# A change to a kernel

A Trainium2 kernel in Tile. Each change is traced through the code before it is run; then its result is given, and at the end why.

## The inputs

From the reference program:

~~~python
D_MODEL = 1024
BATCH = 1
SEQ = 1024
DEPTH = 1
DEC_BATCH = 1
DEC_SEQ = 1024
PAST_LEN = 128
N_MEM = 256
DA_HEADS = 4
DA_DH = D_MODEL // 16
DA_DV = 2 * DA_DH
DA_W = DA_HEADS * DA_DV
CV_W = D_MODEL // 4
CONV_K = 3
MX_HEADS = 4
MX_DH = D_MODEL // 16
MX_W = MX_HEADS * MX_DH
MIX_W = DA_W + CV_W + MX_W
QK_W = 2 * DA_HEADS * DA_DH
SPLITS = (QK_W, QK_W, DA_W, DA_W, CV_W, CV_W, CV_W, CV_W, MX_W, MX_W)
IN_W = sum(SPLITS)
ROPE_THETA = 500000.0
ROT_DIM = DA_DH // 4
Q_BLOCK = 128
ALPHA = (2 * DEPTH) ** 0.25
BETA = (8 * DEPTH) ** -0.25
LN_EPS = 1e-5
kernel_name = "hybrid_diffattn_shortconv_memxattn_encoder"
_first_inputs = setup_inputs
_narrow_inputs = setup_inputs
~~~

The reference program's inputs, by name, type and shape:

~~~text
x_prompt: float32 [1, 1024, 1024]
x_sample: float32 [1, 1024, 1024]
mem_prompt: float32 [1, 256, 1024]
mem_sample: float32 [1, 256, 1024]
in_ln_g: float32 [1024]
in_ln_b: float32 [1024]
w_in: float32 [1, 1024, 3584]
w_mem_kv: float32 [1, 1024, 512]
lam_q1: float32 [1, 64]
lam_k1: float32 [1, 64]
lam_q2: float32 [1, 64]
lam_k2: float32 [1, 64]
subln_g: float32 [1, 128]
conv_w: float32 [1, 3, 256]
w_o: float32 [1, 1024, 1024]
ln_g: float32 [1, 1024]
ln_b: float32 [1, 1024]
~~~

## The kernel

This version passes the check below. Parts that the changes do not touch are left out, as marked.

~~~python
import heapq
import math
from contextlib import ExitStack
import numpy as np
import concourse.bass as bass
import concourse.tile as tile
from concourse import mybir
from concourse.masks import make_identity
from concourse._compat import with_exitstack
F32 = mybir.dt.float32
F32R = mybir.dt.float32r
AF = mybir.ActivationFunctionType
ALU = mybir.AluOpType
AX = mybir.AxisListType
PSUM = bass.MemoryType.PSUM
DRAM = bass.MemoryType.DRAM
P = 128
D = 1024
S = 1024
HS = 512
KB = D // P
H = 4
DH = 64
NMEM = 256
ROT = 16
THETA = 500000.0
ALPHA = 2.0 ** 0.25
EPS = 1e-5
LAM_INIT = 0.8 - 0.6 * math.exp(0.0)
QSCALE = DH ** -0.5
Q0, K0, V0, G0 = 0, 512, 1024, 1536
CB, CC, CH, CG = 2048, 2304, 2560, 2816
QM, GM = 3072, 3328
MKV = 3584
SETS = (("A", 1), ("B", 1), ("N", 6), ("V", 4), ("G", 4), ("CB", 2), ("CC", 2), ("CH", 2), ("CG", 2),
        ("QM", 2), ("GM", 2), ("MK", 2), ("MV", 2))
TILE = {}
# ... lines 38 to 40 left out
NT = len(TILE)
def column_order():
    hc = np.arange(8)[:, None] * DH
    tiles = []
# ... lines 45 to 53 left out
def rope_tables():
# ... lines 55 to 57 left out
    for i, f in enumerate((np.cos, np.sin)):
        t = f(ang).astype(np.float32).T
        full = np.tile(t, (16, 1))
# ... lines 61 to 64 left out
class Flow:
    def __init__(self):
        self.t, self.n, self.due = 0.0, 0, []
    def pe(self, ns):
        self.t += ns
        while self.due and self.due[0][0] <= self.t:
            heapq.heappop(self.due)[2]()
    def after(self, ns, fn):
        done = []
        def once():
            if not done:
                done.append(True)
                fn()
        self.n += 1
        heapq.heappush(self.due, (self.t + ns, self.n, once))
        return once
    def flush(self):
        while self.due:
            self.t = max(self.t, self.due[0][0])
            heapq.heappop(self.due)[2]()
@with_exitstack
def encoder(ctx, tc, x0, x1, xt1, memt, wt, wo, cols, lam4, rope, ln_rows, y0, y1):
    nc = tc.nc
    X, Y = (x0, x1), (y0, y1)
    fl = Flow()
    after = fl.after
    ctx.enter_context(tc.manual_schedule())
    pool = ctx.enter_context(tc.tile_pool(name="sb", bufs=1))
    dram = ctx.enter_context(tc.tile_pool(name="dr", bufs=1, space=DRAM))
    psS = ctx.enter_context(tc.tile_pool(name="psS", bufs=2, space=PSUM))
    psF = ctx.enter_context(tc.tile_pool(name="psF", bufs=2, space=PSUM))
    psT = ctx.enter_context(tc.tile_pool(name="psT", bufs=1, space=PSUM))
    psO = ctx.enter_context(tc.tile_pool(name="psO", bufs=1, space=PSUM))
    BUFS = dict(wraw=2, wh=2, wl=2, raw=2, kst=3, qraw=2, qd=3, vh=2, vl=2, e0=7, e1=2, th=2, tl=2,
                ev=4, gt=2, og=2, sq=1, rb=1, xt=2, cu=1, cy=1, cs=1, small=16)
    def sb(shape, dt, tag, name):
        return pool.tile(shape, dt, tag=tag, name=name, bufs=BUFS.get(tag, 1))
    dma = nc.sync.dma_start
    V, G, A, T = nc.vector, nc.gpsimd, nc.scalar, nc.tensor
    def hi_of(out, x, scale=1.0):
        G.tensor_scalar(out, x, scale, 1.0, op0=ALU.mult, op1=ALU.mult)
    def lo_of(out, x, hi, eng=None):
        (eng or V).tensor_tensor(out, x, hi.bitcast(F32), op=ALU.subtract)
    def flat(t, offset, ap):
        return bass.AP(tensor=t.tensor, offset=t.offset + offset, ap=ap)
    const = {}
    def constants():
        ident = const["ident"] = pool.tile([P, P], F32, name="ident")
        make_identity(nc, ident)
        ones = const["ones"] = pool.tile([P, 1], F32, name="ones")
        G.memset(ones, 1.0)
        mhalf = const["mhalf"] = pool.tile([P, 8], F32, name="mhalf")
        G.memset(mhalf, -0.5)
        ccol = const["ccol"] = pool.tile([P, 32], F32, name="ccol")
        dma(ccol, cols)
        lamt = const["lamt"] = sb([P, 4, DH], F32, "rb", "lamt")
        dma(lamt, flat(lam4, 0, [[0, P], [DH, 4], [1, DH]]))
    def small_constants():
        ccol, lamt = const["ccol"], const["lamt"]
        gain = const["gain"] = pool.tile([P, 1], F32, name="gain")
        V.tensor_scalar(gain, ccol[:, 22:23], 0.5 * (1.0 - LAM_INIT), None, op0=ALU.mult)
        cwh = const["cwh"] = pool.tile([P, 2, 3], F32, name="cwh")
        V.tensor_scalar(cwh, ccol[:, 16:22].rearrange("p (j k) -> p j k", j=2), 0.5, None, op0=ALU.mult)
        lpr = sb([P, 2, DH], F32, "sq", "lpr")
        V.tensor_tensor(lpr[:, 0], lamt[:, 0], lamt[:, 1], op=ALU.mult)
        V.tensor_tensor(lpr[:, 1], lamt[:, 2], lamt[:, 3], op=ALU.mult)
        ls = pool.tile([P, 2], F32, name="ls")
        V.reduce_sum(ls, lpr, axis=AX.X)
        le = pool.tile([P, 2], F32, name="le")
        A.activation(le, ls, AF.Exp)
        lam = const["lam"] = pool.tile([P, 1], F32, name="lam")
        V.tensor_scalar(lam, le[:, 0:1], le[:, 1:2], LAM_INIT, op0=ALU.subtract, op1=ALU.add)
    def dt_(shape, name):
        return dram.tile(shape, F32, name=name)
# ... lines 139 to 146 left out
    stats = [pool.tile([P, 8, 2], F32, name=f"st{g}") for g in range(2)]
    hT = {}
    def new_hT(half):
        for k in range(KB):
            for n in "hl":
                hT[n, k, half] = sb([P, HS], F32R, f"{n}{k}_{half}", f"hT{n}{k}_{half}")
    def row_stats(g, t, xt):
        st = stats[g]
        bs = sb([P, 2, 6], F32, "small", "bs")
        for j in range(2):
            V.bn_stats(bs[:, j, :], xt[:, j * HS:(j + 1) * HS])
        mv = sb([P, 2], F32, "small", "mv")
        V.bn_aggr(mv, bs)
        ve = sb([P, 1], F32, "small", "ve")
        G.tensor_scalar(ve, mv[:, 1:2], 1.0, EPS, op0=ALU.mult, op1=ALU.add)
        G.tensor_tensor(st[:, t, 1:2], ve, const["mhalf"][:, 0:1], op=ALU.pow)
        G.tensor_scalar(st[:, t, 0:1], mv[:, 0:1], -1.0, 1.0, op0=ALU.mult, op1=ALU.mult)
    def load_x():
        xs = []
        for t in range(8):
            x = sb([P, D], F32, "e0", "x")
            dma(x, X[0][t * P:(t + 1) * P, :])
            xs.append(x)
            if t == 3:
                weights_load(("A", 0))
                weights_load(("B", 0))
            yield xs
    def norm_tile(t, x):
        row_stats(0, t, x)
        st = stats[0]
        V.tensor_scalar(x, x, st[:, t, 0:1], st[:, t, 1:2], op0=ALU.add, op1=ALU.mult)
    def norm_transpose(half, xs):
        gcol, bcol = const["ccol"][:, 0:8], const["ccol"][:, 8:16]
        new_hT(half)
        for kb in range(KB):
            pt = psF.tile([P, HS], F32, tag="f", name="pt")
            for i in range(4):
                T.transpose(pt[:, i * P:(i + 1) * P], xs[4 * half + i][:, kb * P:(kb + 1) * P], const["ident"])
            hf = sb([P, HS], F32, "ev", "hf")
            A.activation(hf, pt, AF.Identity, bias=bcol[:, kb:kb + 1], scale=gcol[:, kb:kb + 1])
            hi_of(hT["h", kb, half], hf)
            lo_of(hT["l", kb, half], hf, hT["h", kb, half])
    def stats_step(t):
        x = sb([P, D], F32, "raw", "xs")
        dma(x, X[1][t * P:(t + 1) * P, :])
        def run():
            row_stats(1, t, x)
            if t == 7:
                for i in range(2):
                    after(2000, lambda i=i: dma(flat(st_d, i * S, [[1, P], [P, 8]]), stats[1][:, :, i]))
        after(5000, run)
    def second_norm(half, gap):
        gcol, bcol = const["ccol"][:, 0:8], const["ccol"][:, 8:16]
        rows = sb([P, 2, HS], F32, "cu" if half else "cy", "strow")
        dma(rows, flat(st_d, half * HS, [[0, P], [S, 2], [1, HS]]))
        new_hT(half)
        c = slice(half * HS, half * HS + HS)
        def step(kb):
            x = sb([P, HS], F32, "xt", "xt")
            dma(x, xt1[kb * P:(kb + 1) * P, c])
            hi, lo = hT["h", kb, half], hT["l", kb, half]
            after(2300, lambda: V.tensor_tensor(x, x, rows[:, 0], op=ALU.add))
            after(3000, lambda: G.tensor_tensor(x, x, rows[:, 1], op=ALU.mult))
            after(4100, lambda: A.activation(x, x, AF.Identity, bias=bcol[:, kb:kb + 1], scale=gcol[:, kb:kb + 1]))
            after(4800, lambda: hi_of(hi, x))
            after(5400, lambda: lo_of(lo, x, hi))
        for kb in range(KB):
            after(kb * gap, lambda kb=kb: step(kb))
    raws, split = {}, {}
    def weights_load(key):
        if key not in raws:
            raw = sb([P, D], F32, "wraw", "wraw")
            dma(raw, wt[TILE[key]])
            raws[key] = raw
    def weights_split(key):
        if key not in split:
            weights_load(key)
            raw = raws.pop(key)
            wh = sb([P, D], F32R, "wh", "wh")
            wl = sb([P, D], F32R, "wl", "wl")
            hi_of(wh, raw)
            lo_of(wl, raw, wh, G)
            split[key] = wh, wl
    class Fillers:
        def __init__(self, items):
            self.items = items
            self.i = self.k = 0
            self.tiles = [(it[0], it[1]) if it[0] != "do" else None for it in items]
        def done(self):
            return self.i >= len(self.items)
        def ahead(self, i):
            out = []
            for key in self.tiles[i:]:
                if key is not None and (not out or out[-1] != key):
                    out.append(key)
                if len(out) == 3:
                    break
            return out
        def step(self):
            while not self.done() and self.items[self.i][0] == "do":
                self.items[self.i][1]()
                self.i += 1
            if self.done():
                return False
            name, j, g, half = self.items[self.i]
            key = (name, j)
            if self.k == 0:
                keys = self.ahead(self.i)
                for old in [o for o in split if o not in keys[:2]]:
                    del split[old]
                for n in keys[:2]:
                    weights_split(n)
                if len(keys) > 2:
                    weights_load(keys[2])
                self.ps = psF.tile([P, HS], F32, tag="f", name=f"p{name}")
            wh, wl = split[key]
            kb, ps = self.k, self.ps
            k = slice(kb * P, (kb + 1) * P)
            if name in ("MK", "MV"):
                hh, hl = memh[kb][:, 0], memh[kb][:, 1]
            else:
                hh, hl = hT["h", kb, half], hT["l", kb, half]
            T.matmul(ps, wh[:, k], hh, start=kb == 0, stop=False)
            T.matmul(ps, wh[:, k], hl, start=False, stop=False)
            T.matmul(ps, wl[:, k], hh, start=False, stop=kb == KB - 1)
            self.k += 1
            if self.k == KB:
                self.i += 1
                self.k = 0
                EVAC[name](ps, j, g, half)
            fl.pe(650)
            return True
        def left(self):
            return sum(KB for it in self.items[self.i:] if it[0] != "do") - self.k
    def store(dst, src, ns=1500):
        after(ns, lambda: dma(dst, src))
    rot = {}
    def evac_a(ps, j, g, half):
        cs = sb([P, 2, HS], F32, "cs", "cs")
        dma(cs, rope[half])
        t = [sb([P, HS], F32, "ev", f"rt{i}") for i in range(2)]
        V.tensor_tensor(t[0], ps, cs[:, 0], op=ALU.mult)
        V.tensor_tensor(t[1], ps, cs[:, 1], op=ALU.mult)
        rot["a"] = cs, t
    def evac_b(ps, j, g, half):
        cs, t = rot["a"]
        u = [sb([P, HS], F32, "ev", f"ru{i}") for i in range(2)]
        V.tensor_tensor(u[0], ps, cs[:, 1], op=ALU.mult)
# ... lines 295 to 300 left out
        s = sb([P, HS], F32, "ev", "qks")
        A.activation(s, ps, AF.Copy, scale=QSCALE if j < 3 else 1.0)
# ... lines 303 to 309 left out
    def evac_v(ps, j, g, half):
        s = sb([P, HS], F32, "ev", "vs")
        A.activation(s, ps, AF.Copy)
        if half == 0:
            vhl[g, j] = (sb([P, 8, P], F32R, "vh", "vh"), sb([P, 8, P], F32R, "vl", "vl"))
        vh, vl = (t[:, 4 * half:4 * half + 4, :] for t in vhl[g, j])
        def turn():
            pt = psF.tile([P, 4, P], F32, tag="f", name="pvt")
            for i in range(4):
                T.transpose(pt[:, i, :], s[:, i * P:(i + 1) * P], const["ident"])
            A.activation(vh, pt, AF.Copy)
            lo_of(vl, pt, vh)
        extra.append((fl.t + 2000, turn))
    def silu2(out, ps):
        th = sb([P, HS], F32, "ev", "tanh")
        A.activation(th, ps, AF.Tanh, scale=0.5)
        V.scalar_tensor_tensor(out, th, 1.0, ps, op0=ALU.add, op1=ALU.mult)
    def evac_gate(dst):
        def go(ps, j, g, half):
            s = sb([P, HS], F32, "ev", "gs")
            silu2(s, ps)
            store(dst[g][j, :, half * HS:half * HS + HS], s, 2500)
        return go
    def evac_qm(ps, j, g, half):
        s = sb([P, HS], F32, "ev", "qms")
        A.activation(s, ps, AF.Copy, scale=QSCALE)
        store(qm_d[g][j, :, half * HS:half * HS + HS], s)
    cv = {}
    def evac_cc(ps, j, g, half):
        s = sb([P, HS], F32, "ev", "ccs")
# ... lines 340 to 354 left out
    def evac_cb(ps, j, g, half):
        y = cv["y"][:, half * HS:half * HS + HS]
        V.tensor_tensor(y, ps, y, op=ALU.mult)
    def evac_cg(ps, j, g, half):
        s2 = sb([P, HS], F32, "ev", "s2")
        silu2(s2, ps)
        G.tensor_tensor(s2, s2, cv["y"][:, half * HS:half * HS + HS], op=ALU.mult)
        store(mix_d[g][half][4 + j], s2, 3000)
    memh = []
    def load_mem():
        for kb in range(KB):
            t = sb([P, 2, HS], F32R, "e0" if kb < 7 else "e1", "memh")
            raw = sb([P, HS], F32, "th" if kb % 2 else "tl", "mraw")
            dma(raw, memt[kb])
            hi_of(t[:, 0], raw)
            lo_of(t[:, 1], raw, t[:, 0])
            memh.append(t)
    def evac_mk(ps, j, g, half):
        s = sb([P, HS], F32, "ev", "mks")
        A.activation(s, ps, AF.Copy)
        store(km_d[j], s)
    def evac_mv(ps, j, g, half):
        s = sb([P, HS], F32, "ev", "mvs")
        A.activation(s, ps, AF.Copy)
        def turn():
            pt = psF.tile([P, 4, P], F32, tag="f", name="pmt")
            for i in range(4):
                T.transpose(pt[:, i, :], s[:, i * P:(i + 1) * P], const["ident"])
            o = sb([P, 4, P], F32, "ev", "mvo")
            A.activation(o, pt, AF.Copy)
            store(vm_d.rearrange("t p c -> p t c")[:, :, j * P:(j + 1) * P], o)
        extra.append((fl.t + 2000, turn))
    EVAC = dict(A=evac_a, B=evac_b, N=evac_n, V=evac_v, G=evac_gate(g_d), CB=evac_cb, CC=evac_cc, CH=evac_ch,
                CG=evac_cg, QM=evac_qm, GM=evac_gate(gm_d), MK=evac_mk, MV=evac_mv)
    extra = []
    def run_extra():
        while extra and extra[0][0] <= fl.t:
            extra.pop(0)[1]()
            fl.pe(440)
    class Job:
        def __init__(self, g, h, half):
            self.g, self.h, self.half = g, h, half
            self.mem = h is None
            self.tiles, self.qd, self.k, self.late = [], {}, None, []
        def load_keys(self):
            g, h = self.g, self.h
            if self.mem:
                self.kraw = sb([P, 4, NMEM], F32, "raw", "kmraw")
                for i in range(2):
                    dma(self.kraw[i * DH:(i + 1) * DH],
                        flat(km_d, g * NMEM, [[2 * NMEM, DH], [DH * 2 * NMEM, 4], [1, NMEM]]))
                self.vraw = sb([P, 2, NMEM], F32, "raw", "vmraw")
                dma(self.vraw, vm_d[2 * g:2 * g + 2].rearrange("t p c -> p t c"))
            else:
                self.kraw = []
                for c in range(2):
                    raw = sb([P, S], F32, "raw", "kraw")
                    dma(raw, flat(qk_d[g], (8 + 2 * h + c) * DH * S, [[0, 2], [S, DH], [1, S]]))
                    self.kraw.append(raw)
        def split_keys(self, c):
            if self.mem:
                if c == 0:
                    ks = sb([P, 4, NMEM], F32R, "kst", "kmst")
                    hi_of(ks, self.kraw)
                    lo_of(ks[64:128], self.kraw[64:128], ks[64:128])
                    self.k = [ks]
                else:
                    v = sb([P, 8, 2, DH], F32R, "kst", "vmst")
                    raw = self.vraw.rearrange("p t (h d) -> p (t h) d", d=DH)
                    hi_of(v[:, :, 0, :], raw)
                    lo_of(v[:, :, 1, :], raw, v[:, :, 0, :])
                    self.k.append(v)
            else:
                if c == 0:
                    self.k = []
                ks = sb([P, S], F32R, "kst", "kst")
                hi_of(ks, self.kraw[c])
                lo_of(ks[64:128, :], self.kraw[c][64:128, :], ks[64:128, :])
                self.k.append(ks)
        def load_q(self, i):
            if self.mem:
                raw = sb([P, 4, P], F32, "qraw", "qmraw")
                for r in range(2):
                    dma(raw[r * DH:(r + 1) * DH],
                        flat(qm_d[self.g], self.half * HS + i * P, [[S, DH], [DH * S, 4], [1, P]]))
            else:
                raw = sb([P, HS], F32, "qraw", "qraw")
                dma(raw, flat(qk_d[self.g], (2 * self.h + i) * DH * S + self.half * HS, [[0, 2], [S, DH], [1, HS]]))
            self.qd[i] = raw
        def split_q(self, i):
            raw = self.qd[i]
            qd = sb([P, 2] + list(raw.shape[1:]), F32R, "qd", "qd")
            hi_of(qd[:, 0], raw)
            lo_of(qd[:, 1], raw, qd[:, 0])
            self.qd[i] = qd
        def load_gates(self):
            self.gt = []
            for p in range(2 if self.mem else 1):
                gt = sb([P, HS], F32, "gt", "gt")
                src = gm_d[self.g][p] if self.mem else g_d[self.g][self.h]
                dma(gt, src[:, self.half * HS:self.half * HS + HS])
                self.gt.append(gt)
        def score(self, qt, c):
            ps = psS.tile([P, S], F32, tag="s", name="ps")
# ... lines 459 to 463 left out
                mx = sb([P, 4], F32, "small", "mxm")
                V.tensor_reduce(mx, ps.rearrange("p (h m) -> p h m", h=4), AX.X, ALU.max, negate=True)
                e = sb([P, S], F32, "e0", "em")
                sm = sb([P, 4], F32, "small", "smm")
# ... lines 468 to 470 left out
                r = sb([P, 4], F32, "small", "rm")
# ... lines 472 to 481 left out
                self.sm = sb([P, 2], F32, "small", "sm")
                self.mx = sb([P, 2], F32, "small", "mx")
# ... lines 484 to 493 left out
            if c == 1:
                e = self.e
                r = sb([P, 2], F32, "small", "r")
                def scale():
                    V.reciprocal(r, sm)
                    G.tensor_scalar(e[1], e[1], r[:, 1:2], const["lam"], op0=ALU.mult, op1=ALU.mult)
# ... lines 500 to 504 left out
        def turn(self, u):
            while self.late:
                self.late.pop(0)()
            pt = psT.tile([P, HS], F32, tag="t", name="pt")
            for i in range(4):
                T.transpose(pt[:, i * P:(i + 1) * P], self.tiles[i][:, u * P:(u + 1) * P], const["ident"])
            th = sb([P, HS], F32R, "th", "th")
            A.activation(th, pt, AF.Copy)
            tl = sb([P, HS], F32R, "tl", "tl")
            lo_of(tl, pt, th)
            self.t = th, tl
            fl.pe(440)
        def av(self, u):
            th, tl = self.t
            if self.mem:
                h, kb = u // 2, u % 2
                if kb == 0:
                    self.po = psO.tile([P, HS], F32, tag="o", name="po")
                v = self.k[1][:, kb * 4 + h].rearrange("p s d -> p (s d)")
                T.matmul(self.po, v, th, start=kb == 0, stop=False)
                T.matmul(self.po, v, tl, start=False, stop=kb == 1)
                if kb == 1:
                    self.end_mem(h)
                fl.pe(432)
            else:
                if u == 0:
                    self.po = psO.tile([P, HS], F32, tag="o", name="po")
                vh, vl = vhl[self.g, self.h]
                T.matmul(self.po, vh[:, u, :], th, start=u == 0, stop=False)
                T.matmul(self.po, vl[:, u, :], th, start=False, stop=False)
                T.matmul(self.po, vh[:, u, :], tl, start=False, stop=u == 7)
                fl.pe(648)
                if u == 7:
                    self.end_head()
        def end_mem(self, h):
            po, p, r0 = self.po, h // 2, (h % 2) * DH
            bot = sb([DH, HS], F32, "sq", "bot")
            A.activation(bot, po[DH:P, :], AF.Copy)
            if h % 2 == 0:
                self.og = sb([P, HS], F32, "og", "ogm")
# ... lines 545 to 550 left out
        def end_head(self):
            po = self.po
            self.sq = sb([P, HS], F32, "sq", "sq")
            A.activation(self.sq, po, AF.Square)
            self.og = sb([P, HS], F32, "og", "og")
            V.scalar_tensor_tensor(self.og, po, const["gain"], self.gt[0], op0=ALU.mult, op1=ALU.mult)
        def rms(self):
            if self.mem:
                return
            pr = psO.tile([P, 4], F32, tag="o", name="pr")
            for i in range(4):
                T.matmul(pr[:, i:i + 1], self.sq[:, i * P:(i + 1) * P], const["ones"], start=True, stop=True)
            ms = sb([P, 4], F32, "small", "ms")
            V.tensor_scalar(ms, pr, 1.0 / P, EPS, op0=ALU.mult, op1=ALU.add)
            rs = sb([P, 4], F32, "small", "rs")
            G.tensor_tensor(rs, ms, const["mhalf"][:, 0:4], op=ALU.pow)
            g, h, half, og = self.g, self.h, self.half, self.og
            rd = dram.tile([4, P], F32, name=f"rd{g}_{h}_{half}")
            rb = sb([P, HS], F32, "rb", "rb")
            def back():
                dma(rd.rearrange("i p -> p i"), rs)
                dma(rb, flat(rd, 0, [[0, P], [1, HS]]))
            after(1500, back)
            def fin():
                G.tensor_tensor(og, og, rb, op=ALU.mult)
                store(mix_d[g][half][h], og)
            after(8000, fin)
            fl.pe(100)
    def job_steps(prev, job, nxt):
        out = []
        def add(*fns):
            out.append([f for f in fns if f])
        def pf(fn, *a):
            return (lambda: fn(*a))
        new_head = nxt and not (nxt.g == job.g and nxt.h == job.h)
        for s in range(4):
            if job.mem:
                sc = [[pf(job.score, s, 0)]]
                if s < 3:
                    sc[0].append(pf(job.split_q, s + 1))
                    if s < 2:
                        sc[0].append(pf(job.load_q, s + 2))
            else:
                sc = [[pf(job.score, s, c)] for c in range(2)]
            if s == 1 and nxt and new_head:
                sc[0].append(nxt.load_keys)
            if s == 2 and nxt:
                sc[0].append(pf(nxt.load_q, 0))
                sc[0].append(pf(nxt.load_q, 1))
                if new_head:
                    sc[-1].append(pf(nxt.split_keys, 0))
            if s == 3:
                if nxt:
                    sc[0].append(pf(nxt.split_q, 0))
                    if new_head:
                        sc[-1].append(pf(nxt.split_keys, 1))
                    else:
                        sc[-1].append(lambda: setattr(nxt, "k", job.k))
                    if not nxt.mem:
                        sc[-1].append(pf(nxt.split_q, 1))
            av = lambda u: pf(prev.av, u) if prev else None
            tu = lambda u: pf(prev.turn, u) if prev else None
            if s == 0:
                for x in sc:
                    add(*x)
                add(tu(0))
                add(av(0), tu(1))
                add(av(1))
            elif s == 1:
                add(*sc[0])
                add(tu(2))
                add(*sc[1]) if len(sc) > 1 else None
                add(prev.load_gates if prev else None, av(2), tu(3))
                add(av(3), tu(4))
                add(av(4))
            elif s == 2:
                add(*sc[0])
                add(tu(5))
                add(*sc[1]) if len(sc) > 1 else None
                add(av(5), tu(6))
                add(av(6), tu(7))
                add(av(7))
            else:
                add(*sc[0])
                add(prev.rms if prev else None)
                add(*sc[1]) if len(sc) > 1 else None
        return [x for x in out if x]
    def run(steps, fillers, until):
        total = fillers.left() - sum(KB for it in fillers.items[until:] if it[0] != "do")
        done = 0
        for n, step in enumerate(steps):
            for fn in step:
                fn()
            while done < total * (n + 1) // len(steps):
                fillers.step()
                done += 1
                run_extra()
    W = {}
    def load_wo(n):
        for kb in range(KB):
            raw = sb([P, HS], F32, "ev", "woraw")
            dma(raw, wo[kb * P:(kb + 1) * P, n * HS:(n + 1) * HS])
            wh = sb([P, HS], F32R, f"h{kb}_{n}", f"woh{kb}_{n}")
            hi_of(wh, raw)
            wl = sb([P, HS], F32R, f"l{kb}_{n}", f"wol{kb}_{n}")
            lo_of(wl, raw, wh)
            W[kb, n] = wh, wl
    def load_rows():
        rows = []
        for i, tag in enumerate(("wh", "wl", "wh", "wl")):
            r = sb([P, D], F32, tag, f"lnrow{i}")
            dma(r, flat(ln_rows, i * D, [[0, P], [1, D]]))
            rows.append(r)
        for i in range(2):
            G.tensor_scalar(rows[i], rows[i], ALPHA, 1.0, op0=ALU.mult, op1=ALU.mult)
        W["rows"] = rows
    class Out:
        def __init__(self, g, t):
            self.g, self.t = g, t
        def load(self):
            g, t = self.g, self.t
            self.mr = sb([P, KB, P], F32, "wraw", "mraw")
            dma(self.mr, mix_d[g][t // 4].rearrange("k p c -> p k c")[:, :, (t % 4) * P:(t % 4 + 1) * P])
            self.xt = sb([P, D], F32, "raw", "xr")
            dma(self.xt, X[g][t * P:(t + 1) * P, :])
        def prepare(self):
            self.mh = sb([P, KB, P], F32R, "vh", "mixh")
            hi_of(self.mh, self.mr)
            self.ml = sb([P, KB, P], F32R, "vl", "mixl")
            lo_of(self.ml, self.mr, self.mh)
            xt, st = self.xt, stats[self.g]
            ag, ab = W["rows"][0:2]
            G.tensor_scalar(xt, xt, st[:, self.t, 0:1], st[:, self.t, 1:2], op0=ALU.add, op1=ALU.mult)
            V.tensor_tensor(xt, xt, ag, op=ALU.mult)
            G.tensor_tensor(xt, xt, ab, op=ALU.add)
        def passes(self, n, kb):
            if kb == 0:
                self.ps = psF.tile([P, HS], F32, tag="f", name="pout")
            wh, wl = W[kb, n]
            for ti, (a, b) in enumerate(((self.mh, wh), (self.mh, wl), (self.ml, wh))):
                T.matmul(self.ps, a[:, kb, :], b, start=kb == 0 and ti == 0, stop=kb == KB - 1 and ti == 2)
            if kb == KB - 1:
                c = slice(n * HS, n * HS + HS)
                V.tensor_tensor(self.xt[:, c], self.ps, self.xt[:, c], op=ALU.add)
                if n == 0:
                    self.bs = sb([P, 2, 6], F32, "small", "bso")
                V.bn_stats(self.bs[:, n, :], self.xt[:, c])
                if n == 1:
                    self.finish()
            fl.pe(650)
        def finish(self):
            lg, lb = W["rows"][2:4]
            mv = sb([P, 2], F32, "small", "mvo")
            V.bn_aggr(mv, self.bs)
            ve = sb([P, 1], F32, "small", "veo")
            G.tensor_scalar(ve, mv[:, 1:2], 1.0, EPS, op0=ALU.mult, op1=ALU.add)
            G.tensor_tensor(ve, ve, const["mhalf"][:, 0:1], op=ALU.pow)
            y = sb([P, D], F32, "e0", "yt")
            for n in range(2):
                c = slice(n * HS, n * HS + HS)
                V.scalar_tensor_tensor(y[:, c], self.xt[:, c], mv[:, 0:1], lg[:, c], op0=ALU.subtract, op1=ALU.mult)
            for n in range(2):
                c = slice(n * HS, n * HS + HS)
                V.scalar_tensor_tensor(y[:, c], y[:, c], ve, lb[:, c], op0=ALU.mult, op1=ALU.add)
                dma(Y[self.g][self.t * P:(self.t + 1) * P, c], y[:, c])
    constants()
    xs = []
    for xs in load_x():
        pass
    for t in range(4):
        norm_tile(t, xs[t])
    small_constants()
    norm_transpose(0, xs)
    def items(g, names, halves):
        return [(n.rstrip("0123456789"), int(n.lstrip("ABCGHKMNQV") or 0), g, half)
                for n in names.split() for half in halves]
    def second_half():
        for t in range(4, 8):
            norm_tile(t, xs[t])
        norm_transpose(1, xs)
    first = "A B N0 N3 V0"
    last = "QM0 QM1 GM0 GM1 G3"
    both = (0, 1)
    plan = [
        [(0, "G0 N1 N4", both)], [(0, "V1 N2 N5", both)], [(0, "G1 CC0 CH0", both)], [(0, "V2 CB0 CG0", both)],
        [(0, "G2 CC1 CH1", both)], [(0, "V3 CB1 CG1", both)], [(0, last, (0,))], [(0, last, (1,))],
        [(1, first, (0,)), (1, first, (1,))], [(1, "G0 N1", both)],
        [(1, "N4 N2", both)], [(1, "V1 N5", both)], [(1, "G1 CC0 CH0", both)], [(1, "V2 CB0 CG0", both)],
        [(1, "G2 CC1 CH1", both)], [(1, "V3 CB1 CG1", both)], [(1, last, (0,))], [(1, last, (1,))], [], [],
    ]
    its, until = [], []
    its += items(0, first, (0,)) + [("do", second_half)] + items(0, first, (1,)) + [("do", load_mem)]
    its += [("MK", 0, 0, 0), ("MK", 1, 0, 0), ("MV", 0, 0, 0), ("MV", 1, 0, 0)]
    n_first = len(its)
    for group in plan:
        for g, names, halves in group:
            its += items(g, names, halves)
        until.append(len(its))
    fillers = Fillers(its)
    jobs = [Job(g, h, half) for g in range(2) for h in (0, 1, 2, 3, None) for half in range(2)]
    while fillers.i < n_first:
        fillers.step()
        run_extra()
        if fillers.i == n_first - 3 and fillers.k == 0:
            jobs[0].load_keys()
            jobs[0].load_q(0)
            jobs[0].load_q(1)
        if fillers.i == n_first - 1 and fillers.k == 0:
            for c in range(2):
                jobs[0].split_keys(c)
                jobs[0].split_q(c)
    outs = [Out(g, t) for g in range(2) for t in range(8)]
    for n, job in enumerate(jobs):
        if n in (3, 4, 5, 6):
            for i in range(2):
# ... lines 766 to 769 left out
            load_wo(n - 17)
        if n == 18:
            load_rows()
        steps = job_steps(jobs[n - 1] if n else None, job, jobs[n + 1] if n + 1 < len(jobs) else None)
        run(steps, fillers, until[n])
    outs[0].load()
    outs[1].load()
    outs[0].prepare()
    last_job = jobs[-1]
    last_job.load_gates()
    tail = [(last_job.turn, 0)]
    for u in range(8):
        tail.append((last_job.av, u))
        if u < 7:
            tail.append((last_job.turn, u + 1))
    for i, o in enumerate(outs):
        if 0 < i < len(outs) - 1:
            outs[i + 1].load()
        for n in range(2):
            for kb in range(KB):
                if tail and kb % 2 == 0:
                    for _ in range(2):
                        if tail:
                            f, u = tail.pop(0)
                            f(u)
                o.passes(n, kb)
            if n == 0 and i + 1 < len(outs):
                outs[i + 1].prepare()
    fl.flush()
def kernel(x_prompt, x_sample, mem_prompt, mem_sample, in_ln_g, in_ln_b, w_in, w_mem_kv,
           lam_q1, lam_k1, lam_q2, lam_k2, subln_g, conv_w, w_o, ln_g, ln_b):
    import concourse.bacc as bacc
    from concourse.bass_utils import run_bass_kernel_spmd
    def a(v):
        return np.asarray(v)
    w = np.concatenate([a(w_in)[0], a(w_mem_kv)[0]], axis=1)
    wt = w[:, column_order()].reshape(KB, P, NT, P).transpose(2, 1, 0, 3).reshape(NT, P, KB * P)
    memt = np.concatenate([a(mem_prompt)[0].T, a(mem_sample)[0].T], axis=1).reshape(KB, P, 2 * NMEM)
# ... lines 808 to 820 left out
    args = [nc.dram_tensor(n, v.shape, mybir.dt.from_np(v.dtype), kind="ExternalInput").ap() for n, v in arrays.items()]
    args += [nc.dram_tensor(f"out_{i}", (S, D), F32, kind="ExternalOutput").ap() for i in range(2)]
# ... lines 823 to 827 left out
~~~

## The check

Each version is built for the chip and then run in the instruction-level simulator with its race detector on. The run must end, and the outputs must be finite and agree with the reference within bounds. A version can fail by a data race, a semaphore race, a deadlock, NaN or inf, wrong values, a read of memory that it has not written, or a refusal by the build. The simulator fills memory that was never written with NaN and refuses most reads of bytes that still belong to an earlier tile. Tile gives a tile its slot at its first write; tiles of one tag take their slots in the order in which the code first writes them, while other ready work may be reordered; a deadlock over slots is found when the kernel is built. The race detector takes semaphore waits and drains, with what follows from them, as order. Queue order serves between TensorE's matmuls and transposes, except in the row-tile case below; on another engine it does not order a compute instruction's write after an earlier compute instruction's read, whatever the distance. It also counts as data races, when nothing orders them, two engines on one PSUM bank and 32-partition quadrant, reads included; two matmuls from different row tiles of one tiling mode into one bank and quadrant; and two Pool instructions in which different Q7 cores both read or both write the same 16 partitions, the cores being counted from each operand's start partition. A wait on an engine's compute instruction covers its earlier compute instructions. Most reads of SBUF or PSUM bytes last written under another tensor's name are refused, padding included.

## Change 1, to the kernel above

~~~diff
--- before.py
+++ after.py
@@ -92,11 +92,11 @@
     pool = ctx.enter_context(tc.tile_pool(name="sb", bufs=1))
     dram = ctx.enter_context(tc.tile_pool(name="dr", bufs=1, space=DRAM))
     psS = ctx.enter_context(tc.tile_pool(name="psS", bufs=2, space=PSUM))
-    psF = ctx.enter_context(tc.tile_pool(name="psF", bufs=2, space=PSUM))
+    psF = ctx.enter_context(tc.tile_pool(name="psF", bufs=1, space=PSUM))
     psT = ctx.enter_context(tc.tile_pool(name="psT", bufs=1, space=PSUM))
     psO = ctx.enter_context(tc.tile_pool(name="psO", bufs=1, space=PSUM))
-    BUFS = dict(wraw=2, wh=2, wl=2, raw=2, kst=3, qraw=2, qd=3, vh=2, vl=2, e0=7, e1=2, th=2, tl=2,
-                ev=4, gt=2, og=2, sq=1, rb=1, xt=2, cu=1, cy=1, cs=1, small=16)
+    BUFS = dict(wraw=2, wh=2, wl=2, raw=2, kst=3, qraw=2, qd=3, vh=2, vl=2, e0=8, e1=2, th=2, tl=2,
+                ev=4, gt=2, og=2, sq=1, rb=1, xt=2, cu=1, cy=1, small=16)
     def sb(shape, dt, tag, name):
         return pool.tile(shape, dt, tag=tag, name=name, bufs=BUFS.get(tag, 1))
     dma = nc.sync.dma_start
@@ -161,31 +161,24 @@
         G.tensor_scalar(ve, mv[:, 1:2], 1.0, EPS, op0=ALU.mult, op1=ALU.add)
         G.tensor_tensor(st[:, t, 1:2], ve, const["mhalf"][:, 0:1], op=ALU.pow)
         G.tensor_scalar(st[:, t, 0:1], mv[:, 0:1], -1.0, 1.0, op0=ALU.mult, op1=ALU.mult)
-    def load_x():
-        xs = []
-        for t in range(8):
-            x = sb([P, D], F32, "e0", "x")
-            dma(x, X[0][t * P:(t + 1) * P, :])
-            xs.append(x)
-            if t == 3:
-                weights_load(("A", 0))
-                weights_load(("B", 0))
-            yield xs
-    def norm_tile(t, x):
-        row_stats(0, t, x)
+    xs = []
+    def load_x(t):
+        xs.append(sb([P, D], F32, ("kst", "kst", "kst", "qd", "qd", "qd", "e1", "e1")[t], "x"))
+        dma(xs[t], X[0][t * P:(t + 1) * P, :])
+    def norm_tile(t):
+        row_stats(0, t, xs[t])
         st = stats[0]
-        V.tensor_scalar(x, x, st[:, t, 0:1], st[:, t, 1:2], op0=ALU.add, op1=ALU.mult)
-    def norm_transpose(half, xs):
+        V.tensor_scalar(xs[t], xs[t], st[:, t, 0:1], st[:, t, 1:2], op0=ALU.add, op1=ALU.mult)
+    def norm_transpose(half, kb):
         gcol, bcol = const["ccol"][:, 0:8], const["ccol"][:, 8:16]
-        new_hT(half)
-        for kb in range(KB):
-            pt = psF.tile([P, HS], F32, tag="f", name="pt")
-            for i in range(4):
-                T.transpose(pt[:, i * P:(i + 1) * P], xs[4 * half + i][:, kb * P:(kb + 1) * P], const["ident"])
-            hf = sb([P, HS], F32, "ev", "hf")
-            A.activation(hf, pt, AF.Identity, bias=bcol[:, kb:kb + 1], scale=gcol[:, kb:kb + 1])
-            hi_of(hT["h", kb, half], hf)
-            lo_of(hT["l", kb, half], hf, hT["h", kb, half])
+        pt = psT.tile([P, HS], F32, tag="t", name="pt")
+        for i in range(4):
+            T.transpose(pt[:, i * P:(i + 1) * P], xs[4 * half + i][:, kb * P:(kb + 1) * P], const["ident"])
+        hf = sb([P, HS], F32, "ev", "hf")
+        A.activation(hf, pt, AF.Identity, bias=bcol[:, kb:kb + 1], scale=gcol[:, kb:kb + 1])
+        hi_of(hT["h", kb, half], hf)
+        lo_of(hT["l", kb, half], hf, hT["h", kb, half])
+        fl.pe(440)
     def stats_step(t):
         x = sb([P, D], F32, "raw", "xs")
         dma(x, X[1][t * P:(t + 1) * P, :])
@@ -230,8 +223,8 @@
     class Fillers:
         def __init__(self, items):
             self.items = items
-            self.i = self.k = 0
-            self.tiles = [(it[0], it[1]) if it[0] != "do" else None for it in items]
+            self.i = self.k = self.bank = 0
+            self.tiles = [(it[0], it[1]) if it[0] not in ("do", "out") else None for it in items]
         def done(self):
             return self.i >= len(self.items)
         def ahead(self, i):
@@ -249,6 +242,13 @@
             if self.done():
                 return False
             name, j, g, half = self.items[self.i]
+            if name == "out":
+                outs[8 * g + j].passes(half, self.k)
+                self.k += 1
+                if self.k == KB:
+                    self.i += 1
+                    self.k = 0
+                return True
             key = (name, j)
             if self.k == 0:
                 keys = self.ahead(self.i)
@@ -258,7 +258,7 @@
                     weights_split(n)
                 if len(keys) > 2:
                     weights_load(keys[2])
-                self.ps = psF.tile([P, HS], F32, tag="f", name=f"p{name}")
+                self.ps = self.next_bank(f"p{name}")
             wh, wl = split[key]
             kb, ps = self.k, self.ps
             k = slice(kb * P, (kb + 1) * P)
@@ -276,13 +276,18 @@
                 EVAC[name](ps, j, g, half)
             fl.pe(650)
             return True
+        def next_bank(self, name):
+            self.bank ^= 1
+            return psF.tile([P, HS], F32, tag=f"f{self.bank}", name=name)
+        def side_bank(self, shape, name):
+            return psF.tile(shape, F32, tag=f"f{self.bank ^ 1}", name=name)
         def left(self):
             return sum(KB for it in self.items[self.i:] if it[0] != "do") - self.k
     def store(dst, src, ns=1500):
         after(ns, lambda: dma(dst, src))
     rot = {}
     def evac_a(ps, j, g, half):
-        cs = sb([P, 2, HS], F32, "cs", "cs")
+        cs = sb([P, 2, HS], F32, "raw", "cs")
         dma(cs, rope[half])
         t = [sb([P, HS], F32, "ev", f"rt{i}") for i in range(2)]
         V.tensor_tensor(t[0], ps, cs[:, 0], op=ALU.mult)
@@ -314,11 +319,12 @@
             vhl[g, j] = (sb([P, 8, P], F32R, "vh", "vh"), sb([P, 8, P], F32R, "vl", "vl"))
         vh, vl = (t[:, 4 * half:4 * half + 4, :] for t in vhl[g, j])
         def turn():
-            pt = psF.tile([P, 4, P], F32, tag="f", name="pvt")
+            pt = fillers.side_bank([P, 4, P], "pvt")
             for i in range(4):
                 T.transpose(pt[:, i, :], s[:, i * P:(i + 1) * P], const["ident"])
             A.activation(vh, pt, AF.Copy)
             lo_of(vl, pt, vh)
+            fl.pe(440)
         extra.append((fl.t + 2000, turn))
     def silu2(out, ps):
         th = sb([P, HS], F32, "ev", "tanh")
@@ -361,14 +367,15 @@
         G.tensor_tensor(s2, s2, cv["y"][:, half * HS:half * HS + HS], op=ALU.mult)
         store(mix_d[g][half][4 + j], s2, 3000)
     memh = []
-    def load_mem():
-        for kb in range(KB):
-            t = sb([P, 2, HS], F32R, "e0" if kb < 7 else "e1", "memh")
-            raw = sb([P, HS], F32, "th" if kb % 2 else "tl", "mraw")
-            dma(raw, memt[kb])
-            hi_of(t[:, 0], raw)
-            lo_of(t[:, 1], raw, t[:, 0])
-            memh.append(t)
+    def load_mem(kb):
+        raw = sb([P, HS], F32, ("th", "tl", "og", "gt")[kb % 4], "mraw")
+        dma(raw, memt[kb])
+        memh.append([sb([P, 2, HS], F32R, "e0", "memh"), raw])
+    def split_mem(kb):
+        t, raw = memh[kb]
+        A.activation(t[:, 0], raw, AF.Copy)
+        lo_of(t[:, 1], raw, t[:, 0])
+        memh[kb] = t
     def evac_mk(ps, j, g, half):
         s = sb([P, HS], F32, "ev", "mks")
         A.activation(s, ps, AF.Copy)
@@ -377,20 +384,22 @@
         s = sb([P, HS], F32, "ev", "mvs")
         A.activation(s, ps, AF.Copy)
         def turn():
-            pt = psF.tile([P, 4, P], F32, tag="f", name="pmt")
+            pt = fillers.side_bank([P, 4, P], "pmt")
             for i in range(4):
                 T.transpose(pt[:, i, :], s[:, i * P:(i + 1) * P], const["ident"])
             o = sb([P, 4, P], F32, "ev", "mvo")
             A.activation(o, pt, AF.Copy)
+            fl.pe(440)
             store(vm_d.rearrange("t p c -> p t c")[:, :, j * P:(j + 1) * P], o)
         extra.append((fl.t + 2000, turn))
     EVAC = dict(A=evac_a, B=evac_b, N=evac_n, V=evac_v, G=evac_gate(g_d), CB=evac_cb, CC=evac_cc, CH=evac_ch,
                 CG=evac_cg, QM=evac_qm, GM=evac_gate(gm_d), MK=evac_mk, MV=evac_mv)
     extra = []
     def run_extra():
-        while extra and extra[0][0] <= fl.t:
-            extra.pop(0)[1]()
-            fl.pe(440)
+        while extra and min(extra, key=lambda x: x[0])[0] <= fl.t:
+            nxt = min(extra, key=lambda x: x[0])
+            extra.remove(nxt)
+            nxt[1]()
     class Job:
         def __init__(self, g, h, half):
             self.g, self.h, self.half = g, h, half
@@ -557,7 +566,7 @@
         def rms(self):
             if self.mem:
                 return
-            pr = psO.tile([P, 4], F32, tag="o", name="pr")
+            pr = fillers.side_bank([P, 4], "pr")
             for i in range(4):
                 T.matmul(pr[:, i:i + 1], self.sq[:, i * P:(i + 1) * P], const["ones"], start=True, stop=True)
             ms = sb([P, 4], F32, "small", "ms")
@@ -576,64 +585,52 @@
                 store(mix_d[g][half][h], og)
             after(8000, fin)
             fl.pe(100)
-    def job_steps(prev, job, nxt):
+    def job_steps(job, before, nxt):
+        prev, prev2 = before
         out = []
         def add(*fns):
             out.append([f for f in fns if f])
         def pf(fn, *a):
-            return (lambda: fn(*a))
+            return lambda: fn(*a)
+        def av(j, u):
+            return pf(j.av, u) if j else None
+        def tu(u):
+            return pf(prev.turn, u) if prev else None
         new_head = nxt and not (nxt.g == job.g and nxt.h == job.h)
         for s in range(4):
             if job.mem:
-                sc = [[pf(job.score, s, 0)]]
+                sc = [[pf(job.score, s, 0)], []]
                 if s < 3:
-                    sc[0].append(pf(job.split_q, s + 1))
+                    sc[1].append(pf(job.split_q, s + 1))
                     if s < 2:
-                        sc[0].append(pf(job.load_q, s + 2))
+                        sc[1].append(pf(job.load_q, s + 2))
             else:
                 sc = [[pf(job.score, s, c)] for c in range(2)]
-            if s == 1 and nxt and new_head:
-                sc[0].append(nxt.load_keys)
+            if s == 1:
+                if prev:
+                    sc[0].append(prev.load_gates)
+                if nxt and new_head:
+                    sc[0].append(nxt.load_keys)
             if s == 2 and nxt:
-                sc[0].append(pf(nxt.load_q, 0))
-                sc[0].append(pf(nxt.load_q, 1))
+                sc[1].append(pf(nxt.load_q, 0))
+                sc[1].append(pf(nxt.load_q, 1))
                 if new_head:
-                    sc[-1].append(pf(nxt.split_keys, 0))
-            if s == 3:
-                if nxt:
-                    sc[0].append(pf(nxt.split_q, 0))
-                    if new_head:
-                        sc[-1].append(pf(nxt.split_keys, 1))
-                    else:
-                        sc[-1].append(lambda: setattr(nxt, "k", job.k))
-                    if not nxt.mem:
-                        sc[-1].append(pf(nxt.split_q, 1))
-            av = lambda u: pf(prev.av, u) if prev else None
-            tu = lambda u: pf(prev.turn, u) if prev else None
+                    sc[1].append(pf(nxt.split_keys, 0))
+            if s == 3 and nxt:
+                sc[0].append(pf(nxt.split_q, 0))
+                if new_head:
+                    sc[1].append(pf(nxt.split_keys, 1))
+                else:
+                    sc[1].append(lambda: setattr(nxt, "k", job.k))
+                if not nxt.mem:
+                    sc[1].append(pf(nxt.split_q, 1))
+            add(*sc[0])
             if s == 0:
-                for x in sc:
-                    add(*x)
-                add(tu(0))
-                add(av(0), tu(1))
-                add(av(1))
-            elif s == 1:
-                add(*sc[0])
-                add(tu(2))
-                add(*sc[1]) if len(sc) > 1 else None
-                add(prev.load_gates if prev else None, av(2), tu(3))
-                add(av(3), tu(4))
-                add(av(4))
-            elif s == 2:
-                add(*sc[0])
-                add(tu(5))
-                add(*sc[1]) if len(sc) > 1 else None
-                add(av(5), tu(6))
-                add(av(6), tu(7))
-                add(av(7))
+                add(av(prev2, 7), tu(0))
             else:
-                add(*sc[0])
-                add(prev.rms if prev else None)
-                add(*sc[1]) if len(sc) > 1 else None
+                add(av(prev, 2 * s - 1), tu(2 * s))
+            add(*sc[1])
+            add(pf(prev2.rms) if prev2 and s == 0 else None, av(prev, 2 * s), tu(2 * s + 1))
         return [x for x in out if x]
     def run(steps, fillers, until):
         total = fillers.left() - sum(KB for it in fillers.items[until:] if it[0] != "do")
@@ -666,7 +663,7 @@
         W["rows"] = rows
     class Out:
         def __init__(self, g, t):
-            self.g, self.t = g, t
+            self.g, self.t, self.next = g, t, None
         def load(self):
             g, t = self.g, self.t
             self.mr = sb([P, KB, P], F32, "wraw", "mraw")
@@ -674,9 +671,10 @@
             self.xt = sb([P, D], F32, "raw", "xr")
             dma(self.xt, X[g][t * P:(t + 1) * P, :])
         def prepare(self):
-            self.mh = sb([P, KB, P], F32R, "vh", "mixh")
+            tags = ("e1", "e1") if self.t % 2 else ("vh", "vl")
+            self.mh = sb([P, KB, P], F32R, tags[0], "mixh")
             hi_of(self.mh, self.mr)
-            self.ml = sb([P, KB, P], F32R, "vl", "mixl")
+            self.ml = sb([P, KB, P], F32R, tags[1], "mixl")
             lo_of(self.ml, self.mr, self.mh)
             xt, st = self.xt, stats[self.g]
             ag, ab = W["rows"][0:2]
@@ -685,7 +683,11 @@
             G.tensor_tensor(xt, xt, ab, op=ALU.add)
         def passes(self, n, kb):
             if kb == 0:
-                self.ps = psF.tile([P, HS], F32, tag="f", name="pout")
+                self.ps = fillers.next_bank("pout")
+                if n == 1 and self.next:
+                    self.next.prepare()
+                if n == 0 and self.next and (self.g or self.t):
+                    self.next.load()
             wh, wl = W[kb, n]
             for ti, (a, b) in enumerate(((self.mh, wh), (self.mh, wl), (self.ml, wh))):
                 T.matmul(self.ps, a[:, kb, :], b, start=kb == 0 and ti == 0, stop=kb == KB - 1 and ti == 2)
@@ -713,53 +715,71 @@
                 c = slice(n * HS, n * HS + HS)
                 V.scalar_tensor_tensor(y[:, c], y[:, c], ve, lb[:, c], op0=ALU.mult, op1=ALU.add)
                 dma(Y[self.g][self.t * P:(self.t + 1) * P, c], y[:, c])
-    constants()
-    xs = []
-    for xs in load_x():
-        pass
-    for t in range(4):
-        norm_tile(t, xs[t])
-    small_constants()
-    norm_transpose(0, xs)
     def items(g, names, halves):
         return [(n.rstrip("0123456789"), int(n.lstrip("ABCGHKMNQV") or 0), g, half)
                 for n in names.split() for half in halves]
-    def second_half():
-        for t in range(4, 8):
-            norm_tile(t, xs[t])
-        norm_transpose(1, xs)
     first = "A B N0 N3 V0"
     last = "QM0 QM1 GM0 GM1 G3"
     both = (0, 1)
     plan = [
-        [(0, "G0 N1 N4", both)], [(0, "V1 N2 N5", both)], [(0, "G1 CC0 CH0", both)], [(0, "V2 CB0 CG0", both)],
+        [(0, "N1 N4", both)], [(0, "V1 N2 N5", both)], [(0, "G1 CC0 CH0", both)], [(0, "V2 CB0 CG0", both)],
         [(0, "G2 CC1 CH1", both)], [(0, "V3 CB1 CG1", both)], [(0, last, (0,))], [(0, last, (1,))],
         [(1, first, (0,)), (1, first, (1,))], [(1, "G0 N1", both)],
         [(1, "N4 N2", both)], [(1, "V1 N5", both)], [(1, "G1 CC0 CH0", both)], [(1, "V2 CB0 CG0", both)],
-        [(1, "G2 CC1 CH1", both)], [(1, "V3 CB1 CG1", both)], [(1, last, (0,))], [(1, last, (1,))], [], [],
+        [(1, "G2 CC1 CH1", both)], [(1, "V3 CB1 CG1", both)], [(1, last, (0,))], [(1, last, (1,))],
     ]
-    its, until = [], []
-    its += items(0, first, (0,)) + [("do", second_half)] + items(0, first, (1,)) + [("do", load_mem)]
-    its += [("MK", 0, 0, 0), ("MK", 1, 0, 0), ("MV", 0, 0, 0), ("MV", 1, 0, 0)]
+    its = [("MK", 0, 0, 0), ("MK", 1, 0, 0), ("MV", 0, 0, 0), ("MV", 1, 0, 0)]
+    its += items(0, first, (0,)) + items(0, first + " G0", (1,)) + items(0, "G0", (0,))
     n_first = len(its)
+    until = []
     for group in plan:
         for g, names, halves in group:
             its += items(g, names, halves)
         until.append(len(its))
+    for g in range(2):
+        for t in range(8):
+            its += [("out", t, g, n) for n in range(2)]
+    until += [until[-1] + 2, until[-1] + 4]
     fillers = Fillers(its)
     jobs = [Job(g, h, half) for g in range(2) for h in (0, 1, 2, 3, None) for half in range(2)]
+    outs = [Out(g, t) for g in range(2) for t in range(8)]
+    for a, b in zip(outs, outs[1:]):
+        a.next = b
+    weights_load(("MK", 0))
+    constants()
+    for kb in range(KB):
+        load_mem(kb)
+    for t in range(4):
+        load_x(t)
+    weights_load(("MK", 1))
+    weights_split(("MK", 0))
+    for kb in range(KB):
+        split_mem(kb)
+    new_hT(0)
+    new_hT(1)
+    for t in range(4):
+        norm_tile(t)
+    small_constants()
+    for t in range(4):
+        extra.append((500 + 1500 * t, lambda t=t: load_x(4 + t)))
+    for kb in range(KB):
+        extra.append((10500 + 900 * kb, lambda kb=kb: norm_transpose(0, kb)))
+    for t in range(4):
+        extra.append((20000 + 1500 * t, lambda t=t: norm_tile(4 + t)))
+    for kb in range(KB):
+        extra.append((32000 + 1800 * kb, lambda kb=kb: norm_transpose(1, kb)))
     while fillers.i < n_first:
         fillers.step()
         run_extra()
-        if fillers.i == n_first - 3 and fillers.k == 0:
+        if fillers.k == 4 and fillers.i == n_first - 3:
             jobs[0].load_keys()
             jobs[0].load_q(0)
             jobs[0].load_q(1)
-        if fillers.i == n_first - 1 and fillers.k == 0:
+        if fillers.k == 6 and fillers.i == n_first - 2:
             for c in range(2):
                 jobs[0].split_keys(c)
                 jobs[0].split_q(c)
-    outs = [Out(g, t) for g in range(2) for t in range(8)]
+    before = [None, None]
     for n, job in enumerate(jobs):
         if n in (3, 4, 5, 6):
             for i in range(2):
@@ -770,31 +790,24 @@
             load_wo(n - 17)
         if n == 18:
             load_rows()
-        steps = job_steps(jobs[n - 1] if n else None, job, jobs[n + 1] if n + 1 < len(jobs) else None)
-        run(steps, fillers, until[n])
-    outs[0].load()
-    outs[1].load()
-    outs[0].prepare()
+            outs[0].load()
+            outs[1].load()
+            outs[0].prepare()
+        run(job_steps(job, before, jobs[n + 1] if n + 1 < len(jobs) else None), fillers, until[n])
+        before = [job, before[0]]
     last_job = jobs[-1]
     last_job.load_gates()
-    tail = [(last_job.turn, 0)]
+    last_job.turn(0)
     for u in range(8):
-        tail.append((last_job.av, u))
+        for k in range(5):
+            fillers.step()
+        if u == 0:
+            before[1].av(7)
+        last_job.av(u)
         if u < 7:
-            tail.append((last_job.turn, u + 1))
-    for i, o in enumerate(outs):
-        if 0 < i < len(outs) - 1:
-            outs[i + 1].load()
-        for n in range(2):
-            for kb in range(KB):
-                if tail and kb % 2 == 0:
-                    for _ in range(2):
-                        if tail:
-                            f, u = tail.pop(0)
-                            f(u)
-                o.passes(n, kb)
-            if n == 0 and i + 1 < len(outs):
-                outs[i + 1].prepare()
+            last_job.turn(u + 1)
+    while not fillers.done():
+        fillers.step()
     fl.flush()
 def kernel(x_prompt, x_sample, mem_prompt, mem_sample, in_ln_g, in_ln_b, w_in, w_mem_kv,
            lam_q1, lam_k1, lam_q2, lam_k2, subln_g, conv_w, w_o, ln_g, ln_b):
~~~

### Trace

1. The diff, in order.
- Pools: psF goes to `bufs=1` per tag, e0 7→8, the cs tag goes.
- `load_x`, `norm_tile`: x tiles move to kst, qd, e1; `norm_transpose` works per kb in psT.
- Fillers: "out" items, and tags f0/f1 through `next_bank`/`side_bank`.
- cs moves to "raw"; pvt, pmt and pr move to the side bank.
- `load_mem`/`split_mem`: raws in th/tl/og/gt, hi part by ScalarE.
- `run_extra` picks the earliest entry.
- `job_steps`: av lags turn by one step, across jobs through `prev2`.
- Out: odd t uses e1; load and prepare are chained.
- The prologue, the plan and the tail are rewritten.

2. PSUM and SBUF space. psS is 2 × 4 KiB = 4 banks, f0 and f1 are 2, psT 1, psO 1: 8 of 8. In SBUF, e0 gains `[P, D]` F32 = 4096 B and cs `[P, 2, HS]` gave back 4096 B, so the total is unchanged.

3. Does a side tile evict an open accumulation? With bank=1 the open `ps` is in f1 and pvt/pmt/pr go to f0. The f0 occupant's evacuation is issued when its item ends (`EVAC[name]`), before the side write. The next item flips to f0, after the side tile's readers (`A.activation`, `lo_of`, or the `ms` op) are issued. Tile's release waits order them, and `start=True` on pr clears only its own bank. Parts of evac_b, evac_cc, evac_ch and evac_n are left out.

4. Prologue order. The eight raws fill th, tl, og, gt at two each; memh fills e0 at eight. `weights_load(("MK", 1))` takes the second wraw, and MV0 takes the one that `weights_split(("MK", 0))` frees. ScalarE `AF.Copy` from SBUF fp32 into F32R is a legal form, as it is from PSUM for `th`; `lo_of` then subtracts that same written value.

5. Is hT written before it is read? MK/MV are 32 steps, t ≥ 20800. Transposes of half 0 are due at 10500..16800, so all are issued before A half 0. Half 1 is first read after 72 steps, t ≥ 46800; its transposes are due at 32000..44600 and its `norm_tile` calls at 20000..24500. `load_x(4..7)` is due at 500..5000 and appends in order. The question closes with `run_extra()` after each step.

6. Tags of the x tiles: kst takes x0-x2, qd x3-x5, e1 x6-x7. `split_keys` for job 0 comes in G0 half 1 at k==6, far after 44600, so the slots have no later reader. Keys load at V0 half 1, k==4, five `pe(650)` = 3250 ns after N3's evacuation. A default store is issued after 1500; evac_n's own store is left out.

7. ev has 4 slots. Between evac_a and evac_b, t0 and t1 are held; each hf has both readers issued at once. MV's `mvs` waits 2000 for its turn, before A's evacuation near 30 µs. No overflow appears in the printed lines.

8. e0 in steady state. At s=3 the previous job holds 4 tiles and this one 4: 8 slots. The ninth, at the next s=0, follows `tu(7)`. out0's `yt` comes with the 16th filler of job 18, run after that step's turn 7. Job 19's list has 15 entries and reaches 16 fillers only on the last, again after turn 7. Both find a slot.

9. vh. V2's first half is the first item of plan[3]: 48 fillers over 16 steps, 3 a step, so its evacuation is at index 2, its turn later. V0's last read, `av(prev2, 7)` of job 1, is at index 1 of job 3. V3 in plan[5], and V2/V3 of g=1, repeat this. At n=18 head 3 still holds one vh until job 19; out0 takes the other, out1 uses the two e1 slots, and out2 takes out0's after its last pass.

10. kst, qd, qraw. The mem v tile lives until job 11 s=0; jobs 10/11 hold two more: 3 of 3, and the next split is at job 11 s=2. `nxt.split_q(0)` takes the third qd, and `split_q(1)` follows `score(3, 1)`. Mem at s=2 does `split_q(3)` before `nxt.load_q`.

11. th/tl, po, sq. s=0 issues `av(prev2, 7)`, `tu(0)`, then rms, `av(prev, 0)`, `tu(1)`: two th at most. po of prev2 is read in `end_head` before prev's first po write. sq is read by rms in the same job.

12. og and rb at the thin end. Job 17's og is made at job 19 s=0; its store is issued at most about 8000+650+1500+650 = 10800 ns after rms. The third og, at `av(5)`, comes after about ten fillers (6500), five turns (2200), five avs (2160) and rms (100), 10960, plus the scores' hidden time. Narrow, but in order. rb is read at +8000, within the job.

13. "raw": cs is needed only from A to B. In job 8 both pairs run with no key load, and keys for job 10 load in job 9. At n=18 the mem raws are already split, so out0 and out1 fit.

14. The tail. `last_job.load_gates()` writes two gt tiles while job 18's `av(7)` is still to come (`before[1].av(7)` at u==0). gt has 2 slots, and job 18's gt[1] is presumably read by `end_mem(3)`, whose lines are partly left out. Does the second DMA deadlock? It waits for end_mem(3). That needs turn 7's th/tl (issued), po, and five passes of out2, whose mh/ml come from loads issued during job 19. `last_job.turn(0)` takes the second th. Nothing on that path needs the new gate or a DMA behind it. The wait is therefore one-way; only a builder that refuses a slot whose last reader stands later in the code would stop.

15. Out chain. out1 at n=0 loads out2 after out0's finish, and n=1 prepares it; wraw and raw hold two each. mix_d[1][1] is first read when out11 loads out12, long after job 19's stores.

16. Weighing: no certain fault is found. The riskiest new access is the tail gate load into a slot whose last reader comes later in the code. It closes because `before[1].av(7)` depends on nothing behind that DMA. Next are the og margin and the unseen evac_n store. The forecast is a pass, with a slot deadlock as the main alternative.

Verdict before the run: it passes the check (chance of passing: 66 in 100).

### Result

The version passed the check.

## Why change 1 passed

A near version deadlocked:

~~~text
DeadlockException: Deadlock detected!
Tile mixh_8851 (needed by I-8852, InstTensorScalarPtr from kernel.py::105) is waiting for a slot of tag 'vh' of pool 'sb' (bufs=2); all of that tag's slots are held by mixh_8669, vh_7410.
Tile qmraw_8888 (needed by I-8889, InstDMACopy from kernel.py::447) is waiting for a slot of tag 'qraw' of pool 'sb' (bufs=2); all of that tag's slots are held by qmraw_8807, qmraw_8885.
If the tiles on a line above must be live at the same time, raise bufs= for their tag or give some of them another tag.
  line 835, in kernel: with tile.TileContext(nc) as tc:
~~~

From that version to this one:

~~~diff
--- before.py
+++ after.py
@@ -672,7 +672,8 @@
             dma(self.xt, X[g][t * P:(t + 1) * P, :])
         def prepare(self):
-            self.mh = sb([P, KB, P], F32R, "vh", "mixh")
+            tags = ("e1", "e1") if self.t % 2 else ("vh", "vl")
+            self.mh = sb([P, KB, P], F32R, tags[0], "mixh")
             hi_of(self.mh, self.mr)
-            self.ml = sb([P, KB, P], F32R, "vl", "mixl")
+            self.ml = sb([P, KB, P], F32R, tags[1], "mixl")
             lo_of(self.ml, self.mr, self.mh)
             xt, st = self.xt, stats[self.g]
@@ -722,5 +723,5 @@
     both = (0, 1)
     plan = [
-        [(0, "G0 N1 N4", both)], [(0, "V1 N2 N5", both)], [(0, "G1 CC0 CH0", both)], [(0, "V2 CB0 CG0", both)],
+        [(0, "N1 N4", both)], [(0, "V1 N2 N5", both)], [(0, "G1 CC0 CH0", both)], [(0, "V2 CB0 CG0", both)],
         [(0, "G2 CC1 CH1", both)], [(0, "V3 CB1 CG1", both)], [(0, last, (0,))], [(0, last, (1,))],
         [(1, first, (0,)), (1, first, (1,))], [(1, "G0 N1", both)],
@@ -729,5 +730,5 @@
     ]
     its = [("MK", 0, 0, 0), ("MK", 1, 0, 0), ("MV", 0, 0, 0), ("MV", 1, 0, 0)]
-    its += items(0, first, (0,)) + items(0, first, (1,))
+    its += items(0, first, (0,)) + items(0, first + " G0", (1,)) + items(0, "G0", (0,))
     n_first = len(its)
     until = []
@@ -771,9 +772,9 @@
         fillers.step()
         run_extra()
-        if fillers.k == 0 and fillers.i == n_first - 3:
+        if fillers.k == 4 and fillers.i == n_first - 3:
             jobs[0].load_keys()
             jobs[0].load_q(0)
             jobs[0].load_q(1)
-        if fillers.k == 0 and fillers.i == n_first - 1:
+        if fillers.k == 6 and fillers.i == n_first - 2:
             for c in range(2):
                 jobs[0].split_keys(c)
~~~

The easiest place to break was `outs[1].prepare()`. Job 18 has 16 steps and 16 fillers, so `self.next.prepare()` runs on the ninth filler, after `score(2, 0)`. One `vh` slot then holds out0's `mixh`, still to be read by its n=1 passes. The other holds head 3's `vh`, whose last read is `add(av(prev2, 7), tu(0))` in job 19.

In the near version out1 also asked for `vh`. The message shows this: `mixh_8851` waits while `mixh_8669` (likely out0) and `vh_7410` (likely head 3) hold both slots. Pool stops at I-8852. The next `split_q(3)` stands behind it, so `qmraw_8807` (likely the raw for that split) is not released and `qmraw_8888` waits. Job 18's `score(3, 0)` needs that split, and both out0's last passes and job 19's `av(7)` come after it on TensorE.

`tags = ("e1", "e1") if self.t % 2 else ("vh", "vl")` breaks the cycle: in the printed lines e1 has no mem-job user. out2 asks for `vh` again on job 19's ninth filler, after out0's passes and after `av(7)` at index 1. The deciding rule is the message's: a tile waits while all slots of its tag are held.

The older kernel issued `av(7)` at s=2 of the following job, and prepared outs only after the last `run`.

On a chip. No chip run of this version is shown, and a pass in the simulator leaves that open.

The trace in hindsight. The forecast was right. Step 9 decided it: "head 3 still holds one vh until job 19; out0 takes the other, out1 uses the two e1 slots" is exactly what the near version lacked. Step 16 nevertheless named the tail gate load as the riskiest access. Recounts agree: 32 × 650 = 20800, 72 × 650 = 46800, and 10960 against 10800 for `og`. Step 14 rested on left-out `end_mem` lines ("presumably"), and step 5's hT timing leaned on no unseen line. The result settles, for this build, that the gate slot whose last reader is issued later and the thin `og` margin are both accepted, as is the unseen `evac_n` store.

To carry over. When a change delays a tile's last read into a later job and also moves the epilogue's allocations earlier, count the holders of each shared tag at the new allocation. Then check whether the waiting write sits on an in-order queue ahead of work that those holders' last reads need.
